# Transformer trunk with latent attention, state-space mixing and MLP layers

A Trainium2 kernel in Tile, and a series of changes to it. Each change is traced through the code, then its result is given.

The kernel carries 256 tokens of width 2048 through attention, state-space and MLP layers, with the residual held in SBUF as eight [128, 512] tiles. Weights stream through `Flow`, which loads units ahead of use and splits each into a float32r high part and a remainder, so that three matmuls per product recover most of fp32 precision. Products accumulate in PSUM banks drawn from the pools `acc`, `sm` and `yp`, ScalarE and VectorE evacuate them, and these two and GpSimd normalise and combine them in SBUF. In `ssm_body` a Python-side clock `at` with the helpers `when` and `small` decides where the small per-group steps are issued between the large products. Tile generates the semaphores, and a slot is reused only after every access to the tile before it.

## The inputs

The reference program's inputs, by name, type and shape:

~~~text
x: float32 [1, 256, 2048]
positions: int32 [1, 256]
mix_norm_g: float32 [2, 2048]
mlp_norm_g: float32 [2, 2048]
mlp_w_in: float32 [2, 2048, 8192]
mlp_w_out: float32 [2, 8192, 2048]
mla_w_in: float32 [1, 2048, 1088]
mla_q_norm_g: float32 [1, 512]
mla_w_uq: float32 [1, 512, 3072]
mla_kv_norm_g: float32 [1, 512]
mla_w_ukv: float32 [1, 512, 4096]
mla_qk_norm_q: float32 [1, 192]
mla_qk_norm_k: float32 [1, 192]
mla_w_o: float32 [1, 2048, 2048]
ssm_w_in: float32 [1, 2048, 10304]
ssm_conv_w: float32 [1, 4, 6144]
ssm_conv_b: float32 [1, 6144]
ssm_dt_bias: float32 [1, 64]
ssm_a_log: float32 [1, 64]
ssm_d: float32 [1, 64]
ssm_norm_g: float32 [1, 4096]
ssm_w_out: float32 [1, 4096, 2048]
~~~

## The kernel

This version passes the check below. Parts that the changes do not touch are left out, as marked.

~~~python
import math
from contextlib import ExitStack
import numpy as np
import concourse.bacc as bacc
import concourse.bass as bass
import concourse.tile as tile
from concourse import bass_utils, mybir
F32 = mybir.dt.float32
F32R = mybir.dt.float32r
I32 = mybir.dt.int32
AF = mybir.ActivationFunctionType
ALU = mybir.AluOpType
AX = mybir.AxisListType
PSUM = bass.MemoryType.PSUM
P = 128
S = 256
D = 2048
FF = 8192
EPS = 1e-6
HEADS = 16
UNITS = 8
HD = 192
GROUPS = 8
SCALE = HD ** -0.5
NEG = -1.0e30
LEAST = -3.0e38
MAGIC = 12582912.0
C_ID, C_G0, C_GQ, C_GK, C_MQ, C_TRI, C_SEL = 0, 128, 144, 336, 528, 656, 784
C_INV, C_DTB, C_ALOG, C_CW, C_CB, C_DSK, C_END = 848, 880, 944, 1008, 1200, 1248, 1312
# ... lines 30 to 40 left out
class Unit:
    def __init__(self, key, nk, n, loads, make):
        self.key, self.nk, self.n, self.loads, self.make = key, nk, n, loads, make
class Load:
    def __init__(self, pool, src):
        self.pool, self.src, self.tile = pool, src, None
class Flow:
    def __init__(self, nc, pools, seq, ahead):
        self.nc, self.pools, self.ahead = nc, pools, ahead
        self.units = [u for entry in seq for u in entry(self)]
        self.loaded, self.done, self.at = 0, 0, 0
        self.split = {}
    def fetch(self, ld, cuts=None, beside=None):
        n = ld.src.shape[-1]
        ld.tile = self.pools[ld.pool].tile([P, 1024], F32, tag=ld.pool, name=f"w{ld.pool}{self.loaded}")
# ... lines 56 to 59 left out
    def load(self, upto, cuts=None, beside=None):
        while self.loaded < min(upto, len(self.units)):
            for ld in self.units[self.loaded].loads:
                self.fetch(ld, cuts, beside)
            self.loaded += 1
    def halves(self, raw, n, step=None):
        nc = self.nc
        h = self.pools["wh"].tile([P, 1024], F32R, tag="wh", name=f"wh{self.done}")
        lo = self.pools["wl"].tile([P, 1024], F32R, tag="wl", name=f"wl{self.done}")
# ... lines 69 to 73 left out
    def narrow_halves(self, raw):
        nc = self.nc
        out = []
        for q, p in enumerate(("wh", "wl")):
            t = self.pools[p].tile([P, 1024], F32R, tag=p, name=f"{p}{self.done}")
# ... lines 79 to 84 left out
    def convert(self, upto):
        while self.done < min(upto, len(self.units)):
            self.load(self.done + 1)
            self.split[self.done] = self.units[self.done].make()
            self.done += 1
    def next(self, key):
        j, u = self.at, self.units[self.at]
        assert u.key == key, (u.key, key)
        self.load(j + 1 + self.ahead[0])
        self.convert(j + 1 + self.ahead[1])
        self.at += 1
        return u, self.split.pop(j)
    def more(self, key):
        return self.at < len(self.units) and self.units[self.at].key == key
    def piece(self, key):
        while True:
            u, (h, lo) = self.next(key)
# ... lines 102 to 105 left out
            if end:
                return
def classical(key, src, nk=4, n=512):
    def units(flow):
        out = []
        if n == 64:
# ... lines 112 to 118 left out
    return units
def part(key, src):
    def units(flow):
        ld = Load("raw", src)
        return [Unit(key, 2, 512, [ld], lambda: flow.halves(ld.tile, 1024))]
    return units
def seven(layer, p, src):
    state = {}
    def quarter(d, i, j):
        return src[2 * i + d // 2, 2 * p + j][:, (d % 2) * 1024:(d % 2) * 1024 + 1024]
    def unit(flow, name, d):
        nc = flow.nc
        st = state.setdefault(d, {})
# ... lines 132 to 149 left out
        def load(k, pool, q):
            st[k] = Load(pool, quarter(d, *q))
            return st[k]
# ... lines 153 to 157 left out
class Trunk:
    def __init__(self, tc, ctx, d, out):
        self.tc, self.nc, self.d, self.out = tc, tc.nc, d, out
        nc = self.nc
        pool = lambda name, bufs, **kw: ctx.enter_context(tc.tile_pool(name=name, bufs=bufs, **kw))
# ... lines 163 to 168 left out
        self.gb = pool("gb", 2)
        self.wp = {"raw": pool("raw", 6), "wh": pool("wh", 4), "wl": pool("wl", 4)}
        self.queue, self.pump = [], None
        self.nsm = 0
        self.uid = 0
    def name(self, s):
        self.uid += 1
        return f"{s}_{self.uid}"
    def banks(self, ctx, *sizes):
        pools = [ctx.enter_context(self.tc.tile_pool(name=name, bufs=n, space=PSUM, reuse_waits="tile"))
                 for name, n in zip(("acc", "sm", "yp"), sizes)]
        self.acc, self.sm, self.yp = pools + pools[-1:] * (3 - len(pools))
    def ps(self, pool, name):
        return pool.tile([P, 512], F32, tag=pool.name, name=self.name(name))
    def later(self, n, fn):
        self.queue.append([n, fn])
    def tick(self):
        ready = []
        for e in self.queue:
            e[0] -= 1
        ready = [e for e in self.queue if e[0] < 0]
        self.queue = [e for e in self.queue if e[0] >= 0]
        for e in ready:
            e[1]()
        if self.pump:
            self.pump()
    def drain(self):
        while self.queue:
            self.tick()
    def stat(self, n):
        return self.st.tile([P, 16], F32, tag="st", name=self.name("st"))[:, :n]
    def scratch(self):
        return self.s2.tile([P, 512], F32, tag="s2", name=self.name("s2"))
    def acc_tile(self):
        return self.ps(self.acc, "acc")
    def bank(self, wide=True):
        if wide == "acc":
            return self.acc_tile()
        self.nsm += 1
        if wide and self.nsm % 2:
            return self.ps(self.yp, "yp")
        return self.ps(self.sm, "sm")
    def ktile(self, pool, dt=F32R):
        return pool.tile([P, 4, 256], dt, tag=pool.name, name=self.name(pool.name))
    def rsqrt(self, ssq, n, width, eps=EPS, scale=None):
# ... lines 214 to 219 left out
        return r
    def square_sum(self, src, acc, scale=1.0):
        n = src.shape[-1]
        junk = self.scratch()
        self.nc.scalar.activation(junk[:, :n], src, AF.Square, scale=scale, accum_out=acc)
    def split_out(self, h, lo, src):
        self.nc.scalar.activation(h, src, AF.Copy)
        self.nc.vector.tensor_tensor(lo, src, h.bitcast(F32), ALU.subtract)
    def transposes(self, src, h, lo, t, wide=True):
        sl = slice(t * P, (t + 1) * P)
        self.transposed(src, h[:, :, sl], lo[:, :, sl], wide)
    def transposed(self, src, h, lo, wide=True):
        b = self.bank(wide)
        for j in range(4):
            self.nc.tensor.transpose(b[:, j * P:(j + 1) * P], src[:, j * P:(j + 1) * P], self.ident)
        self.split_out(h, lo, b.rearrange("p (k n) -> p k n", k=4))
    def block(self, keys, lhs, n=512, accs=None, first=True, last=True, mid=()):
        nc = self.nc
        if accs is None:
            accs = [self.acc_tile() for _ in range(2)]
        kt = 0
        for ik, key in enumerate(keys):
            for nk, wh, wl, end in self.flow.piece(key):
                en = last and ik == len(keys) - 1 and end
                for q in range(nk):
                    for t in range(2):
                        ah, al = lhs(kt + q, t)
                        nc.tensor.matmul(accs[t][:, :n], ah, wh[:, q, :], start=first and kt + q == 0, stop=False)
                        nc.tensor.matmul(accs[t][:, :n], al, wh[:, q, :], start=False, stop=False)
                for q in range(nk):
                    for t in range(2):
                        nc.tensor.matmul(accs[t][:, :n], lhs(kt + q, t)[0], wl[:, q, :], start=False, stop=en and q == nk - 1)
                kt += nk
                if not end:
                    for fn in mid:
                        fn()
            self.tick()
        return accs
    def products(self, accs, key, lhs, kt, first, last):
        nc = self.nc
        u, (h, lo) = self.flow.next(key)
        for q in range(2):
            k = 2 * kt + q
            wh, wl = h[:, q * 512:(q + 1) * 512], lo[:, q * 512:(q + 1) * 512]
            for t, b in enumerate(accs):
                ah, al = lhs(k, t)
                nc.tensor.matmul(b, ah, wh, start=first and q == 0, stop=False)
                nc.tensor.matmul(b, ah, wl, start=False, stop=False)
                nc.tensor.matmul(b, al, wh, start=False, stop=last and q == 1)
    def narrow_block(self, key, tiles, then, lag=1):
        nc = self.nc
        w = [t.rearrange("p (k n) -> p k n", n=P) for t in self.flow.next(key)[1]]
        acc = self.bank(False)
        for kt in range(16):
            for i in range(2):
                nc.tensor.matmul(acc[:, :256], w[kt // 8][:, kt % 8], tiles[kt // 4][i][:, kt % 4],
                                 start=kt == 0 and i == 0, stop=kt == 15 and i == 1)
        s = self.scratch()
        nc.vector.tensor_copy(s[:, :256], acc[:, :256])
        def fold():
            b = self.bank(False)
            for t in range(2):
                nc.tensor.matmul(b[:, t * 64:(t + 1) * 64], s[:, t * P:(t + 1) * P], self.cst[:, C_SEL:C_SEL + 64],
                                 start=True, stop=True)
            then(b)
        self.later(lag, fold)
        self.tick()
    def from_tiles(self, tiles, off=0):
        def lhs(kt, t):
            h, lo = tiles[(kt + off) // 4]
            sl = slice(t * P, (t + 1) * P)
            return h[:, (kt + off) % 4, sl], lo[:, (kt + off) % 4, sl]
        return lhs
    def boundary_begin(self, gain, by_tile=False):
        self.nx = {} if by_tile else [None] * 4
        self.by_tile = by_tile
        self.nx_ssq = self.stat(8)
        self.nx_gain = gain
    def gain_tile(self, src):
        t = self.gb.tile([P, 512], F32, tag="gb", name=self.name("gb"))
        self.nc.sync.dma_start(t, src)
        return t
    def finalize(self, nb, accs, wide=True):
        nc = self.nc
        g = self.gain_tile(self.nx_gain[nb])
# ... lines 305 to 321 left out
    def boundary_end(self):
        self.xT = self.nx
        self.set_rstd(self.nx_ssq)
# ... lines 325 to 334 left out
    def add_residual(self, nb, accs):
        for t in range(2):
            x = self.x[t][nb]
            self.nc.vector.tensor_tensor(x, accs[t], x, ALU.add)
    def start(self, seq):
        nc, d = self.nc, self.d
        self.flow = Flow(nc, self.wp, seq, (6, 3))
        cst = self.c.tile([P, C_END], F32, name="cst")
        self.cst = cst
        self.ident = cst[:, C_ID:C_ID + P]
        self.mhalf = self.c.tile([P, 16], F32, name="mhalf")
        warm = self.s2.tile([P, 512], F32R, tag="s2", name="warm")
# ... lines 347 to 355 left out
        def some_x():
            j, k = parts.pop(0)
            nc.sync.dma_start(raws[j][:, k], d["xT"][j][:, k])
# ... lines 359 to 362 left out
        self.pos = self.c.tile([P, 2], I32, name="pos")
        self.x = [[self.res.tile([P, 512], F32, name=f"x{t}{n}") for n in range(4)] for t in range(2)]
        self.rs_pool = [self.c.tile([P, 4], F32, name=f"rs{i}") for i in range(2)]
# ... lines 366 to 397 left out
    def mlp(self, layer, gain):
        with ExitStack() as ctx:
            self.banks(ctx, 4, 2, 2)
            mp = ctx.enter_context(self.tc.tile_pool(name="mlp", bufs=1, reuse_waits="tile"))
            for name, n in (("rx", 4), ("ry", 1)):
                self.flow.pools[name] = ctx.enter_context(self.tc.tile_pool(name=name, bufs=n, reuse_waits="tile"))
            self.flow.ahead = (4, 3)
            self.mlp_body(mp, layer, gain)
    def combinations(self, mp, xa):
        nc = self.nc
        f, S = {}, {}
        def whole(i, t):
            pool = "rx" if len(f) < 3 else "ry"
            f[i, t] = self.flow.pools[pool].tile([P, 1024], F32, tag=pool, name=self.name("xf"))
# ... lines 412 to 414 left out
        def put(name, src, pool):
            S[name] = [(self.ktile(self.xtp).rearrange("p a b -> p (a b)") if pool is None else
                        pool.tile([P, 1024], F32R, name=self.name("s" + name))).rearrange("p (k n) -> p k n", n=P)
                       for _ in range(2)]
            self.split_out(*[v.rearrange("p k n -> p (k n)") for v in S[name]], src)
        def less(out, a, b):
            nc.vector.tensor_tensor(out, a, b, ALU.subtract)
            return out
# ... lines 423 to 433 left out
        def three():
            put("N3", f[1, 0], None)
        return S, (one, two, three)
    def mlp_body(self, mp, layer, gain):
# ... lines 438 to 446 left out
        def relu(src, t):
            r = self.scratch()
            nc.scalar.activation(r, src, AF.Relu, scale=rs[t])
            return r
        def lhs_x(kt, t):
            return [v[:, kt % 8] for v in xa[kt // 8, t]]
        def lhs_u(pp):
            return self.from_tiles([us[pp, 0], us[pp, 1]])
# ... lines 455 to 459 left out
        def when(us, fn):
            due.append((at[0] + us, fn))
        def move(us):
            at[0] += us
            for e in [e for e in due if e[0] <= at[0]]:
                due.remove(e)
                e[1]()
        def turn(r, p, j, t, us):
            fn = hidden(r, p, j, t)
            at[1] = max(at[0] + us, at[1] + TR_GAP)
            due.append((at[1], lambda: fn(False)))
        def pair_of_banks(pool):
            return [pool.tile([P, 512], F32, tag=pool.name, name=self.name(pool.name)) for _ in range(2)]
        sub = lambda o, a, b: nc.vector.tensor_tensor(o, a, b, ALU.subtract)
        plus = lambda o, a, b: nc.vector.tensor_tensor(o, a, b, ALU.add)
        def relu_in_place(r, t):
            nc.scalar.activation(r, r, AF.Relu, scale=rs[t])
            return r
        def after(name, p):
            if name == "M1":
                v["m1"] = self.scratch()
                nc.scalar.activation(v["m1"], bank["M1"], AF.Copy)
            elif name in ("N5", "N6"):
                v[name] = p
                if v.get("N5") != p or v.get("N6") != p:
                    return
                w, c, e = (self.scratch() for _ in range(3))
                sub(w, bank["N6"], v["m1"])
                plus(c, bank["N5"], w)
                plus(w, bank["N7"], w)
                plus(e, bank["N7"], c)
                v["w"], v["c"] = w, c
                turn(relu_in_place(e, 1), p, 1, 1, TR[0])
            elif name == "N4":
                sub(v["w"], bank["N4"], v["w"])
                turn(relu_in_place(v["w"], 1), p, 0, 1, TR[1])
            elif name == "M2":
                plus(v["m1"], bank["M2"], v["m1"])
                turn(relu_in_place(v["m1"], 0), p, 0, 0, TR[2])
            elif name == "N3":
                plus(v["c"], bank["N3"], v["c"])
                turn(relu_in_place(v["c"], 0), p, 1, 0, TR[3])
# ... lines 502 to 505 left out
        for tok in tokens:
            key = (tok[0], layer) + tok[1:]
            if tok[0] == "s":
# ... lines 509 to 512 left out
                if count.setdefault(name, 0) % 4 == 0:
                    pool = self.sm if name == "N7" else self.acc
                    bank[name] = pool.tile([P, 512], F32, tag=pool.name, name=self.name("st"))
# ... lines 516 to 557 left out
        if gain is not None:
            self.boundary_end()
    def result(self, t, nb, cols, acc):
        x = self.x[t][nb][:, cols]
        self.nc.vector.tensor_tensor(x, acc[:, cols], x, ALU.add)
        self.nc.sync.dma_start(self.out[t * P:(t + 1) * P, nb * 512 + cols.start:nb * 512 + cols.stop], x)
    def last_block(self, keys, lhs):
        units = [(wh, wl) for key in keys for nk, wh, wl, end in self.flow.piece(key)]
        for t, cols in ((0, slice(0, 512)), (1, slice(0, 256)), (1, slice(256, 512))):
# ... lines 567 to 574 left out
    def rope_tables(self, mp):
        nc = self.nc
        self.cc = mp.tile([P, 4, 64], F32, name="cc")
        self.ss = mp.tile([P, 4, 64], F32, name="ss")
        posf = self.stat(2)
        nc.vector.tensor_copy(posf, self.pos)
        ang = mp.tile([P, 2, 2, 32], F32, name="ang")
        inv = self.cst[:, C_INV:C_INV + 32]
        raw = mp.tile([P, 2, 32], F32, name="angr")
        for t in range(2):
            nc.vector.tensor_scalar(raw[:, t], inv, posf[:, t:t + 1], None, ALU.mult)
        hi = mp.tile([P, 2, 32], F32R, name="angh")
# ... lines 587 to 590 left out
        tot = mp.tile([P, 128], F32, name="angs")
        pr = mp.tile([P, 128], F32, name="angp")
        rd = mp.tile([P, 128], F32, name="angq")
        def fraction(v, c=MAGIC):
            nc.vector.tensor_scalar(rd, v, c, c, ALU.add, ALU.subtract)
            nc.vector.tensor_tensor(v, v, rd, ALU.subtract)
# ... lines 597 to 631 left out
    def rope(self, mp, x):
        nc = self.nc
        m = x.shape[2]
        cc, ss = (v.rearrange("p (t h) f -> p t h f", t=2)[:, :, 0:m] for v in (self.cc, self.ss))
        a = mp.tile([P, 4, 64], F32, tag="ropea", name=self.name("ra"), bufs=1).rearrange("p (t h) f -> p t h f", t=2)[:, :, 0:m]
        b = mp.tile([P, 4, 64], F32, tag="ropeb", name=self.name("rb"), bufs=1).rearrange("p (t h) f -> p t h f", t=2)[:, :, 0:m]
        nc.gpsimd.tensor_tensor(a, x, cc, ALU.mult)
        nc.gpsimd.tensor_tensor(b[:, :, :, 0:32], x[:, :, :, 32:64], ss[:, :, :, 0:32], ALU.mult)
        nc.gpsimd.tensor_tensor(b[:, :, :, 32:64], x[:, :, :, 0:32], ss[:, :, :, 32:64], ALU.mult)
        nc.gpsimd.tensor_tensor(x, a, b, ALU.add)
# ... lines 642 to 656 left out
    def mla(self, gain):
        nc, d = self.nc, self.d
        with ExitStack() as ctx:
            mp = ctx.enter_context(self.tc.tile_pool(name="mla", bufs=1, reuse_waits="tile"))
            self.mla_body(mp, gain)
    def mla_body(self, mp, gain):
        nc, d = self.nc, self.d
        cq = [mp.tile([P, 4, 256], F32R, name=f"cq{i}") for i in range(2)]
        ckv = [mp.tile([P, 4, 256], F32R, name=f"ckv{i}") for i in range(2)]
        mask = mp.tile([P, 384], F32, name="mask")
# ... lines 667 to 678 left out
        kro = mp.tile([P, 2, 64], F32, name="kro")
        krss = mp.tile([P, 4], F32, name="krss")
        kraw = mp.tile([P, 2, 64], F32, name="kraw")
# ... lines 682 to 693 left out
        U = [dict() for _ in range(UNITS)]
        def s0q(u):
            U[u]["q"] = self.block([("uq", u)], cqT, n=384)
        def q_stats(u):
            accs = U[u]["q"]
            ssq = self.stat(4)
            for t in range(2):
                for h in range(2):
                    self.square_sum(accs[t][:, h * HD:(h + 1) * HD], ssq[:, 2 * t + h:2 * t + h + 1])
            U[u]["qr"] = self.rsqrt(ssq, 4, HD)
        def q_norm(u):
            accs, r = U[u]["q"], U[u]["qr"]
            qn = mp.tile([P, 2, 2 * HD], F32, tag="qn", name=f"qn{u}", bufs=2)
            for turned in (True, False):
                for t in range(2):
                    for h in range(2):
                        o, i, n = (256 + h * 64, P, 64) if turned else (h * P, 0, P)
                        nc.vector.scalar_tensor_tensor(qn[:, t, o:o + n], accs[t][:, h * HD + i:h * HD + i + n],
                                                       r[:, 2 * t + h:2 * t + h + 1], gq[:, i:i + n], ALU.mult, ALU.mult)
                if turned:
                    self.rope(mp, qn[:, :, 256:384].rearrange("p t (h f) -> p t h f", h=2))
            U[u]["qn"] = qn
        def s0kv(u, mid=()):
            accs = self.block([("ukv", u)], ckvT, mid=mid)
            v = mp.tile([P, 2, 2, P], F32, tag="v", name=f"v{u}", bufs=3)
            ssq, tot = self.stat(4), self.stat(4)
            for t in range(2):
                for h in range(2):
                    self.square_sum(accs[t][:, h * P:(h + 1) * P], ssq[:, 2 * t + h:2 * t + h + 1], scale=HD ** -0.5)
            nc.gpsimd.tensor_tensor(tot, ssq, krss, ALU.add)
            for t in range(2):
                nc.scalar.activation(v[:, t].rearrange("p h f -> p (h f)"), accs[t][:, 256:512], AF.Copy)
            U[u]["kv"], U[u]["kr"], U[u]["v"] = accs, self.rsqrt(tot, 4, 0), v
        def k_norm(u):
            accs, r = U[u]["kv"], U[u]["kr"]
            kn = mp.tile([P, 2, 2 * HD], F32, tag="kn", name=f"kn{u}", bufs=2)
            for t in range(2):
                for h in range(2):
                    rc = r[:, 2 * t + h:2 * t + h + 1]
                    nc.vector.scalar_tensor_tensor(kn[:, t, h * P:(h + 1) * P], accs[t][:, h * P:(h + 1) * P], rc, gk[:, 0:P],
                                                   ALU.mult, ALU.mult)
                    nc.scalar.activation(kn[:, t, 256 + h * 64:320 + h * 64], kro[:, t], AF.Copy, scale=rc)
            U[u]["kn"] = kn
        def s1(u, name):
            src = U[u][name + "n"]
            dst = self.ktile(self.xtp, F32)
            if name == "q":
                nc.gpsimd.memset(dst[64:128, 2], 0.0)
                nc.gpsimd.memset(dst[0:64, 3], 0.0)
            for i in range(2):
                b = self.bank()
                parts = 2 - i
                for j in range(parts):
                    for t in range(2):
                        o = j * 256 + t * P
                        k = (2 * i + j) * P
                        nc.tensor.transpose(b[:, o:o + P], src[:, t, k:k + P], self.ident)
                v = b[:, :parts * 256].rearrange("p (k n) -> p k n", k=parts)
                if i and name == "q":
                    for h in range(2):
                        r = slice(64 * h, 64 * h + 64)
                        nc.scalar.activation(dst[r, 2 + h], b[r, 0:256], AF.Copy)
                elif (i == 0) == (name == "q"):
                    nc.vector.tensor_copy(dst[:, 2 * i:2 * i + parts], v)
                else:
                    nc.scalar.activation(dst[:, 2 * i:2 * i + parts], v, AF.Copy)
            U[u][name + "T"] = dst
        def s2(u):
            qT, kT = U[u]["qT"], U[u]["kT"]
            p = self.ktile(self.xtp, F32).rearrange("p a b -> p (a b)")
            mx, nm, sm, rc = self.stat(4), self.stat(4), self.stat(4), self.stat(4)
            spans = ((0, P), (P, 384))
            for h in range(2):
                b = self.bank()
                q0, q1 = qT[:, h], qT[:, 2 + h]
                k0, k1 = kT[:, h], kT[:, 2]
                for o, n in ((0, P), (P, 256)):
                    nc.tensor.matmul(b[:, o:o + n], q0[:, o:o + P], k0[:, :n], start=True, stop=False)
                    nc.tensor.matmul(b[:, o:o + n], q1[:, o:o + P], k1[:, :n], start=False, stop=True)
                for i, (a, z) in enumerate(spans):
                    j = 2 * h + i
                    nc.vector.tensor_tensor_reduce(p[:, h * 384 + a:h * 384 + z], b[:, a:z], mask[:, a:z], 1.0, LEAST,
                                                   ALU.add, ALU.max, mx[:, j:j + 1])
                U[u]["nm"] = nc.vector.tensor_scalar(nm[:, 2 * h:2 * h + 2], mx[:, 2 * h:2 * h + 2], -SCALE, None, ALU.mult)
                for i, (a, z) in enumerate(spans):
                    j = 2 * h + i
                    v = p[:, h * 384 + a:h * 384 + z]
                    nc.scalar.activation(v, v, AF.Exp, bias=nm[:, j:j + 1], scale=SCALE, accum_out=sm[:, j:j + 1])
                nc.vector.reciprocal(rc[:, 2 * h:2 * h + 2], sm[:, 2 * h:2 * h + 2])
                for i, (a, z) in enumerate(spans):
                    j = 2 * h + i
                    nc.vector.tensor_scalar(p[:, h * 384 + a:h * 384 + z], p[:, h * 384 + a:h * 384 + z], rc[:, j:j + 1],
                                            None, ALU.mult)
            U[u]["p"] = p
# ... lines 788 to 799 left out
        def s4(u):
            pT, v = U[u]["pT"], U[u]["v"]
            b = self.bank()
            for h in range(2):
                o = h * 256
                nc.tensor.matmul(b[:, o:o + 256], v[:, 0, h], pT[:, h * 384:h * 384 + 256], start=True, stop=False)
                nc.tensor.matmul(b[:, o + P:o + 256], v[:, 1, h], pT[:, h * 384 + 256:h * 384 + 384], start=False, stop=True)
            h, lo = oT[u // 2]
            k = (u % 2) * 2
            self.split_out(h[:, k:k + 2], lo[:, k:k + 2], b.rearrange("p (k n) -> p k n", k=2))
            U[u].clear()
        lhs = self.from_tiles(oT)
        wo = lambda nb, qs: [("wo", q, nb) for q in qs]
        def wob(nb, q, accs=None):
            return self.block(wo(nb, [q]), self.from_tiles(oT, 4 * q), accs=accs, first=q == 0, last=q == 3)
# ... lines 815 to 826 left out
        for u in range(UNITS):
# ... lines 828 to 834 left out
            else:
                wob(0, 2, a0)
            if u:
                s4(u - 1)
            s2(u)
            if u + 2 < UNITS:
                with self.tc.issue_after(U[u]["nm"].ins):
                    q_norm(u + 2)
                s0kv(u + 2)
            elif u == UNITS - 2:
                wob(0, 1, a0)
            else:
                self.boundary_begin(gain, True)
                a1 = wob(1, 0)
            s3(u)
# ... lines 850 to 857 left out
        self.finalize(1, a1)
        for nb in (2, 3):
            self.finalize(nb, self.block(wo(nb, range(4)), lhs))
        self.boundary_end()
    def ssm(self, gain):
        with ExitStack() as ctx:
            self.banks(ctx, 4, 4)
            sp = ctx.enter_context(self.tc.tile_pool(name="ssm", bufs=1, reuse_waits="tile"))
            dp = ctx.enter_context(self.tc.tile_pool(name="cum", bufs=1, space=bass.MemoryType.DRAM))
            self.ssm_body(sp, dp, gain)
    def ssm_body(self, sp, dp, gain):
        nc, d, cst = self.nc, self.d, self.cst
        lhs_x = self.from_tiles(self.xT)
        xT, rs = self.xT, self.rs
        dt = sp.tile([P, 2, 64], F32, name="dt")
        cumT = sp.tile([P, 2, 64], F32, name="cumT")
        edge = sp.tile([P, 2, 64], F32, name="edge")
        cumD = dp.tile([32, 2 * S], F32, name="cumD")
        cb, fm, xg, xd, yT, ws = {}, {}, {}, {}, {}, {}
        waiting, ready, gated = [], set(), set()
        at, due = [0.0, 0.0], []
        count = [0]
        def when(us, fn):
            count[0] += 1
            due.append((at[0] + us, count[0], fn))
        def small(us, fn, gap=2.6):
            at[1] = max(at[0] + us, at[1] + gap)
            when(at[1] - at[0], fn)
        def move(us):
            at[0] += us
            while due and min(due)[0] <= at[0]:
                e = min(due)
                due.remove(e)
                e[2]()
# ... lines 892 to 894 left out
        def evac(accs):
            ev = []
            for t in range(2):
                e = self.scratch()
                nc.scalar.activation(e, accs[t], AF.Copy, scale=rs[t])
                ev.append(e)
            return ev
        def conv(ev, ct, dst, after, lag=5):
            def half(j):
                b = self.ps(self.sm, "sm")
                for k in range(2):
                    for t in range(2):
                        o = k * 256 + t * P
                        nc.tensor.transpose(b[:, o:o + P], ev[t][:, (2 * j + k) * P:(2 * j + k + 1) * P], self.ident)
                at[0] += 0.45
                a = self.scratch()
                for k in range(2):
                    c = ct + 2 * j + k
                    wc = lambda i: cst[:, C_CW + 4 * c + i:C_CW + 4 * c + i + 1]
                    v, o = b[:, k * 256:(k + 1) * 256], a[:, k * 256:(k + 1) * 256]
                    nc.scalar.activation(o, v, AF.Identity, bias=cst[:, C_CB + c:C_CB + c + 1], scale=wc(3))
                    for i in (2, 1, 0):
                        m = 3 - i
                        nc.vector.scalar_tensor_tensor(o[:, m:256], v[:, 0:256 - m], wc(i), o[:, m:256], ALU.mult, ALU.add)
                nc.scalar.activation(dst(j, a), a, AF.Silu)
                if j:
                    after()
            small(lag, lambda: half(0))
            small(lag, lambda: half(1), 4.0)
        def bc_done(name, i, accs):
            t = self.ktile(self.k4, F32)
            fm[name, i] = t
            def after():
                if ("B", i) in fm and ("C", i) in fm and name == "C":
                    for g in range(4 * i, 4 * i + 4):
                        small(7, lambda g=g: cb_group(g))
            conv(evac(accs), (32 if name == "B" else 40) + 4 * i,
                 lambda j, a: t[:, 2 * j:2 * j + 2].rearrange("p a b -> p (a b)"), after, 8)
        def cb_group(g):
            B, C = fm["B", g // 4][:, g % 4], fm["C", g // 4][:, g % 4]
            b = self.ps(self.sm, "sm")
            nc.tensor.matmul(b[:, 0:256], B[:, 0:P], C, start=True, stop=True)
            nc.tensor.matmul(b[:, 256:384], B[:, P:256], C[:, P:256], start=True, stop=True)
            at[0] += 0.65
            t = sp.tile([P, 3, P], F32, name=f"cb{g}")
            for i in range(2):
                nc.vector.tensor_tensor(t[:, i], b[:, 2 * i * P:2 * i * P + P], diagonal(), ALU.mult)
            nc.scalar.activation(t[:, 2], b[:, P:256], AF.Copy)
            cb[g] = t
        def dt_products():
            w = [t.rearrange("p (k n) -> p k n", n=P) for t in self.flow.next(("si", "dt", 0, 0))[1]]
            acc = self.ps(self.sm, "sm")
            for kt in range(16):
                for i in range(2):
                    nc.tensor.matmul(acc[:, :256], w[kt // 8][:, kt % 8], xT[kt // 4][i][:, kt % 4],
                                     start=kt == 0 and i == 0, stop=kt == 15 and i == 1)
            v = self.scratch()
            nc.vector.tensor_copy(v[:, :256], acc[:, :256])
            def fold():
                b = self.ps(self.sm, "sm")
                for t in range(2):
                    nc.tensor.matmul(b[:, t * 64:(t + 1) * 64], v[:, t * P:(t + 1) * P], cst[:, C_SEL:C_SEL + 64],
                                     start=True, stop=True)
                dt_chain(b)
            small(4, fold)
        def dt_chain(b):
            work = self.scratch()
            v, e, z, q = (work[:, i * P:(i + 1) * P].rearrange("p (t h) -> p t h", t=2) for i in range(4))
            for t in range(2):
                nc.vector.scalar_tensor_tensor(v[:, t], b[:, t * 64:(t + 1) * 64], rs[t], cst[:, C_DTB:C_DTB + 64],
                                               ALU.mult, ALU.add)
            more = self.scratch()
            s, la = (more[:, i * P:(i + 1) * P].rearrange("p (t h) -> p t h", t=2) for i in range(2))
            aneg = more[:, 256:320]
            nc.scalar.activation(e, v, AF.Abs)
            nc.scalar.activation(e, e, AF.Exp, scale=-1.0)
            nc.scalar.activation(aneg, cst[:, C_ALOG:C_ALOG + 64], AF.Exp)
            nc.vector.tensor_scalar(s, e, 2.0, None, ALU.add)
            nc.vector.reciprocal(s, s)
            nc.vector.tensor_tensor(s, s, e, ALU.mult)
            nc.vector.tensor_tensor(z, s, s, ALU.mult)
            nc.vector.tensor_scalar(q, z, 1.0 / 17, None, ALU.mult)
            for c in (15, 13, 11, 9, 7, 5, 3):
                nc.vector.scalar_tensor_tensor(q, q, 1.0 / c, z, ALU.add, ALU.mult)
            nc.vector.scalar_tensor_tensor(q, q, 1.0, s, ALU.add, ALU.mult)
            nc.vector.tensor_scalar(v, v, 0.0, None, ALU.max)
            nc.vector.scalar_tensor_tensor(dt, q, 2.0, v, ALU.mult, ALU.add)
            for t in range(2):
                nc.vector.scalar_tensor_tensor(la[:, t], dt[:, t], -1.0, aneg, ALU.mult, ALU.mult)
            ones = self.scratch()
            nc.gpsimd.memset(ones[:, 0:P], 1.0)
            keep = self.scratch()
            cum = keep[:64, 0:256]
            def cums():
                b = self.ps(self.sm, "sm")
                nc.tensor.matmul(b[:64, 0:P], la[:, 0], diagonal(), start=True, stop=True)
                nc.tensor.matmul(b[:64, P:256], la[:, 0], ones[:, 0:P], start=True, stop=False)
                nc.tensor.matmul(b[:64, P:256], la[:, 1], diagonal(), start=False, stop=True)
                at[0] += 0.7
                nc.scalar.activation(cum, b[:64, 0:256], AF.Copy)
                nc.scalar.dma_start(cumD.rearrange("a (b s) -> (a b) s", b=2), cum)
                small(2, back)
            def back():
                b = self.ps(self.sm, "sm")
                for t in range(2):
                    nc.tensor.transpose(b[:, t * 64:(t + 1) * 64], cum[:, t * P:(t + 1) * P], self.ident[:64, :64])
                nc.tensor.matmul(b[:, 128:192], ones[:, 0:P], la[:, 0], start=True, stop=True)
                at[0] += 0.4
                nc.vector.tensor_copy(cumT.rearrange("p t h -> p (t h)"), b[:, 0:128])
                for t in range(2):
                    nc.vector.tensor_tensor(edge[:, t], b[:, 128:192], cumT[:, t], ALU.subtract)
                nc.scalar.activation(edge[:, 0], edge[:, 0], AF.Exp)
                nc.scalar.activation(edge[:, 1], edge[:, 1], AF.Exp, scale=-1.0)
                nc.vector.tensor_tensor(edge[:, 0], edge[:, 0], dt[:, 0], ALU.mult)
            small(15, cums)
        def x_done(g, accs):
            fmx = [None, None]
            ev = evac(accs)
            xg[g], xd[g] = [None, None], [None, None]
            def dst(j, a):
                fmx[j] = a
                return a
            def back(t):
                b = self.ps(self.sm, "sm")
                for k in range(4):
                    o = (k % 2) * 256 + t * P
                    nc.tensor.transpose(b[:, k * P:(k + 1) * P], fmx[k // 2][:, o:o + P], self.ident)
                at[0] += 0.45
                x = sp.tile([P, 512], F32, tag="xtm", name=f"xtm{g}_{t}", bufs=XTM)
                nc.scalar.activation(x, b, AF.Copy)
                w = sp.tile([P, 512], F32, tag="xd", name=f"xd{g}_{t}", bufs=XD)
                nc.vector.tensor_tensor(heads_of(w), heads_of(x), spread(dt[:, t], g), ALU.mult)
                xg[g][t], xd[g][t] = x, w
                if t == 0:
                    xw = self.scratch()
                    nc.gpsimd.tensor_tensor(heads_of(xw), heads_of(x), spread(edge[:, 0], g), ALU.mult)
                    small(6, lambda: across(xw))
                nc.gpsimd.tensor_tensor(heads_of(x), heads_of(x), spread(cst[:, C_DSK:C_DSK + 64], g), ALU.mult)
                if t:
                    waiting.append(g)
                    if len(waiting) == 1:
                        heads(g)
            def across(xw):
                b = self.ps(self.sm, "sm")
                nc.tensor.matmul(b, cb[g][:, 2], xw, start=True, stop=True)
                at[0] += 0.9
                far = self.scratch()
                nc.vector.tensor_tensor(heads_of(far), heads_of(b), spread(edge[:, 1], g), ALU.mult)
                nc.gpsimd.tensor_tensor(xg[g][1], xg[g][1], far, ALU.add)
            def after():
                small(10, lambda: back(0))
                small(10, lambda: back(1))
            conv(ev, 4 * g, dst, after)
        def heads(g):
            cm = []
            for i in range(4):
                m = sp.tile([P, 2, 2, P], F32, tag="cm", name=f"cm{g}_{i}", bufs=4)
                nc.sync.dma_start(m.rearrange("p a t n -> p (a t n)"), cumD[4 * g + i:4 * g + i + 1].to_broadcast([P, 2 * S]))
                cm.append(m)
            def exponent(i):
                for k in range(2):
                    for t in range(2):
                        h = 8 * g + 2 * i + k
                        nc.scalar.activation(cm[i][:, k, t], cm[i][:, k, t], AF.Relu, bias=cumT[:, t, h:h + 1], scale=-1.0)
            def decay():
                for m in cm:
                    nc.scalar.activation(m, m, AF.Exp, scale=-1.0)
                scores = cb[g][:, 0:2].rearrange("p t n -> p (t n)").unsqueeze(1).to_broadcast([P, 2, 2 * P])
                for m in cm:
                    v = m.rearrange("p a t n -> p a (t n)")
                    nc.vector.tensor_tensor(v, v, scores, ALU.mult)
                small(10, product)
            def product():
                y = [self.ps(self.yp, "y") for t in range(2)]
                for t in range(2):
                    for i in range(8):
                        o = slice(i * 64, (i + 1) * 64)
                        for r in (slice(0, 64), slice(64, 128)):
                            nc.tensor.matmul(y[t][r, o], cm[i // 2][:, i % 2, t, r], xd[g][t][:, o], start=True, stop=True)
                at[0] += 1.8
                at[1] = max(at[1], at[0])
                for t in range(2):
                    nc.vector.tensor_tensor(xg[g][t], xg[g][t], y[t], ALU.add)
                waiting.pop(0)
                if waiting:
                    heads(waiting[0])
                def done():
                    ready.add(g)
                    gate(g)
                when(2, done)
            for i in range(4):
                when(3 + 2.2 * i, lambda i=i: exponent(i))
            when(11, decay)
# ... lines 1088 to 1094 left out
        def gate(g):
# ... lines 1096 to 1115 left out
            small(10, lambda: turn(1))
            small(12, lambda: gated.add(g))
        done = {"B": lambda i, a: bc_done("B", i, a), "C": lambda i, a: bc_done("C", i, a), "x": x_done, "z": z_done}
        accs = None
        for tok in ssm_plan():
            kind = tok[0]
            if kind == "dt":
                dt_products()
                move(3.9)
            elif kind == "o":
                _, i, nb, o = tok
                if o == 0:
                    assert 2 * i in gated and 2 * i + 1 in gated, (tok, at[0], gated)
                    out = [self.acc_tile() for _ in range(2)]
                self.products(out, ("so", i, nb, o), self.from_tiles(yT_of(yT, i)), o, o == 0, o == 3)
                if o == 3:
                    self.add_residual(nb, out)
                move(2.72)
            else:
                _, name, i, o = tok
                if o == 0:
                    accs = [self.acc_tile() for _ in range(2)]
                self.products(accs, ("si", name, i, o), lhs_x, o, o == 0, o == 7)
                if o % 2:
                    self.tick()
                if o == 7:
                    done[name](i, accs)
                move(2.72)
        while due:
            assert at[0] < 1e6
            move(max(0.0, min(due)[0] - at[0]))
        assert len(gated) == GROUPS
        self.boundary_begin(gain, True)
        for pair in ((0, 1), (2, 3)):
            accs = {}
            for nb in pair:
                accs[nb] = self.block([("so", 6, nb)], self.from_tiles(yT_of(yT, 3)), last=False)
            for nb in pair:
                self.block([("so", 7, nb)], self.from_tiles([yT[7]]), accs=accs[nb], first=False)
                self.finalize(nb, accs[nb], False)
        self.boundary_end()
def yT_of(yT, i):
    return [yT[2 * i], yT[2 * i + 1]]
XTM, XD = 6, 4
# ... lines 1160 to 1172 left out
X_AT = (1, 2, 3, 3)
SSM_ORDER = ["B0", "dt0", "C0", "x0", "x1", "B1", "C1", "z0", "z1", "x2", "x3", "o0", "z2", "z3", "x4", "x5", "o1",
             "z4", "z5", "x6", "x7", "o201", "z6", "z7", "o223"]
B12 = "raw"
WARM = 7
LATE5 = ()
TR = (10, 8, 7, 7, 5)
TR_GAP = 4
PAUSE = 2.7
# ... lines 1182 to 1286 left out
def pieces(w, n=512):
    K, N = w.shape
    return np.ascontiguousarray(w.reshape(K // 512, 4, P, N // n, n).transpose(0, 3, 2, 1, 4)).reshape(K // 512, N // n, P, 4 * n)
def narrow(w):
    return np.ascontiguousarray(w.reshape(16, P, 64).transpose(1, 0, 2)).reshape(P, 1024)
def rows(v, n):
    return np.ascontiguousarray(np.broadcast_to(v.reshape(-1, 1, n), (v.size // n, P, n)))
def kernel(x, positions, mix_norm_g, mlp_norm_g, mlp_w_in, mlp_w_out,
# ... lines 1295 to 1333 left out
    d = {k: nc.dram_tensor(k, v.shape, I32 if k == "pos" else F32, kind="ExternalInput").ap() for k, v in a.items()}
    out = nc.dram_tensor("out", (S, D), F32, kind="ExternalOutput").ap()
# ... lines 1336 to 1340 left out
~~~

## The check

Each version is built for the chip and then run in the instruction-level simulator with its race detector on. The run must end, and the outputs must be finite and agree with the reference within bounds. A version can fail by a data race (a PSUM bank conflict among them), a semaphore race, a deadlock, NaN or inf, wrong values, a read of memory that it has not written, or a refusal by the build. The simulator fills memory that was never written with NaN and refuses most reads of bytes that still belong to an earlier tile. Tile gives a tile its slot at its first write; tiles of one tag take their slots in the order in which the code first writes them, while other ready work may be reordered; a deadlock over slots is found when the kernel is built.

## Change 1, to the kernel above

This one passes the check and is taken as given; some later changes start from it.

~~~diff
--- before.py
+++ after.py
@@ -177,7 +177,7 @@
     def banks(self, ctx, *sizes):
         pools = [ctx.enter_context(self.tc.tile_pool(name=name, bufs=n, space=PSUM, reuse_waits="tile"))
                  for name, n in zip(("acc", "sm", "yp"), sizes)]
-        self.acc, self.sm, self.yp = pools + pools[-1:] * (3 - len(pools))
+        self.acc, self.sm, self.yp = pools * 3 if len(pools) == 1 else pools
     def ps(self, pool, name):
         return pool.tile([P, 512], F32, tag=pool.name, name=self.name(name))
     def later(self, n, fn):
@@ -704,14 +704,13 @@
         def q_norm(u):
             accs, r = U[u]["q"], U[u]["qr"]
             qn = mp.tile([P, 2, 2 * HD], F32, tag="qn", name=f"qn{u}", bufs=2)
-            for turned in (True, False):
-                for t in range(2):
-                    for h in range(2):
-                        o, i, n = (256 + h * 64, P, 64) if turned else (h * P, 0, P)
-                        nc.vector.scalar_tensor_tensor(qn[:, t, o:o + n], accs[t][:, h * HD + i:h * HD + i + n],
-                                                       r[:, 2 * t + h:2 * t + h + 1], gq[:, i:i + n], ALU.mult, ALU.mult)
-                if turned:
-                    self.rope(mp, qn[:, :, 256:384].rearrange("p t (h f) -> p t h f", h=2))
+            for t in range(2):
+                for h in range(2):
+                    rc = r[:, 2 * t + h:2 * t + h + 1]
+                    for o, i, n in ((h * P, 0, P), (256 + h * 64, P, 64)):
+                        nc.vector.scalar_tensor_tensor(qn[:, t, o:o + n], accs[t][:, h * HD + i:h * HD + i + n], rc,
+                                                       gq[:, i:i + n], ALU.mult, ALU.mult)
+            self.rope(mp, qn[:, :, 256:384].rearrange("p t (h f) -> p t h f", h=2))
             U[u]["qn"] = qn
         def s0kv(u, mid=()):
             accs = self.block([("ukv", u)], ckvT, mid=mid)
@@ -774,7 +773,7 @@
                     j = 2 * h + i
                     nc.vector.tensor_tensor_reduce(p[:, h * 384 + a:h * 384 + z], b[:, a:z], mask[:, a:z], 1.0, LEAST,
                                                    ALU.add, ALU.max, mx[:, j:j + 1])
-                U[u]["nm"] = nc.vector.tensor_scalar(nm[:, 2 * h:2 * h + 2], mx[:, 2 * h:2 * h + 2], -SCALE, None, ALU.mult)
+                nc.vector.tensor_scalar(nm[:, 2 * h:2 * h + 2], mx[:, 2 * h:2 * h + 2], -SCALE, None, ALU.mult)
                 for i, (a, z) in enumerate(spans):
                     j = 2 * h + i
                     v = p[:, h * 384 + a:h * 384 + z]
@@ -838,8 +837,7 @@
                 s4(u - 1)
             s2(u)
             if u + 2 < UNITS:
-                with self.tc.issue_after(U[u]["nm"].ins):
-                    q_norm(u + 2)
+                q_norm(u + 2)
                 s0kv(u + 2)
             elif u == UNITS - 2:
                 wob(0, 1, a0)
@@ -861,7 +859,7 @@
         self.boundary_end()
     def ssm(self, gain):
         with ExitStack() as ctx:
-            self.banks(ctx, 4, 4)
+            self.banks(ctx, 4, 2, 2)
             sp = ctx.enter_context(self.tc.tile_pool(name="ssm", bufs=1, reuse_waits="tile"))
             dp = ctx.enter_context(self.tc.tile_pool(name="cum", bufs=1, space=bass.MemoryType.DRAM))
             self.ssm_body(sp, dp, gain)
@@ -899,7 +897,7 @@
                 nc.scalar.activation(e, accs[t], AF.Copy, scale=rs[t])
                 ev.append(e)
             return ev
-        def conv(ev, ct, dst, after, lag=5):
+        def conv(ev, ct, dst, after):
             def half(j):
                 b = self.ps(self.sm, "sm")
                 for k in range(2):
@@ -919,8 +917,8 @@
                 nc.scalar.activation(dst(j, a), a, AF.Silu)
                 if j:
                     after()
-            small(lag, lambda: half(0))
-            small(lag, lambda: half(1), 4.0)
+            small(2.5, lambda: half(0))
+            small(2.5, lambda: half(1), 4.0)
         def bc_done(name, i, accs):
             t = self.ktile(self.k4, F32)
             fm[name, i] = t
@@ -929,7 +927,7 @@
                     for g in range(4 * i, 4 * i + 4):
                         small(7, lambda g=g: cb_group(g))
             conv(evac(accs), (32 if name == "B" else 40) + 4 * i,
-                 lambda j, a: t[:, 2 * j:2 * j + 2].rearrange("p a b -> p (a b)"), after, 8)
+                 lambda j, a: t[:, 2 * j:2 * j + 2].rearrange("p a b -> p (a b)"), after)
         def cb_group(g):
             B, C = fm["B", g // 4][:, g % 4], fm["C", g // 4][:, g % 4]
             b = self.ps(self.sm, "sm")
@@ -956,7 +954,7 @@
                     nc.tensor.matmul(b[:, t * 64:(t + 1) * 64], v[:, t * P:(t + 1) * P], cst[:, C_SEL:C_SEL + 64],
                                      start=True, stop=True)
                 dt_chain(b)
-            small(4, fold)
+            small(3, fold)
         def dt_chain(b):
             work = self.scratch()
             v, e, z, q = (work[:, i * P:(i + 1) * P].rearrange("p (t h) -> p t h", t=2) for i in range(4))
@@ -1006,7 +1004,7 @@
                 nc.scalar.activation(edge[:, 0], edge[:, 0], AF.Exp)
                 nc.scalar.activation(edge[:, 1], edge[:, 1], AF.Exp, scale=-1.0)
                 nc.vector.tensor_tensor(edge[:, 0], edge[:, 0], dt[:, 0], ALU.mult)
-            small(15, cums)
+            small(8, cums)
         def x_done(g, accs):
             fmx = [None, None]
             ev = evac(accs)
@@ -1042,8 +1040,8 @@
                 nc.vector.tensor_tensor(heads_of(far), heads_of(b), spread(edge[:, 1], g), ALU.mult)
                 nc.gpsimd.tensor_tensor(xg[g][1], xg[g][1], far, ALU.add)
             def after():
-                small(10, lambda: back(0))
-                small(10, lambda: back(1))
+                small(7, lambda: back(0))
+                small(7, lambda: back(1))
             conv(ev, 4 * g, dst, after)
         def heads(g):
             cm = []
@@ -1063,9 +1061,9 @@
                 for m in cm:
                     v = m.rearrange("p a t n -> p a (t n)")
                     nc.vector.tensor_tensor(v, v, scores, ALU.mult)
-                small(10, product)
+                small(8, product)
             def product():
-                y = [self.ps(self.yp, "y") for t in range(2)]
+                y = [self.ps(self.sm, "y") for t in range(2)]
                 for t in range(2):
                     for i in range(8):
                         o = slice(i * 64, (i + 1) * 64)
@@ -1126,7 +1124,7 @@
                 _, i, nb, o = tok
                 if o == 0:
                     assert 2 * i in gated and 2 * i + 1 in gated, (tok, at[0], gated)
-                    out = [self.acc_tile() for _ in range(2)]
+                    out = [self.ps(self.yp, "so") for _ in range(2)]
                 self.products(out, ("so", i, nb, o), self.from_tiles(yT_of(yT, i)), o, o == 0, o == 3)
                 if o == 3:
                     self.add_residual(nb, out)
~~~

## Change 2, on top of change 1

~~~diff
--- before.py
+++ after.py
@@ -1067,8 +1067,7 @@
                 for t in range(2):
                     for i in range(8):
                         o = slice(i * 64, (i + 1) * 64)
-                        for r in (slice(0, 64), slice(64, 128)):
-                            nc.tensor.matmul(y[t][r, o], cm[i // 2][:, i % 2, t, r], xd[g][t][:, o], start=True, stop=True)
+                        nc.tensor.matmul(y[t][:, o], cm[i // 2][:, i % 2, t], xd[g][t][:, o], start=True, stop=True)
                 at[0] += 1.8
                 at[1] = max(at[1], at[0])
                 for t in range(2):
~~~

In `product`, one matmul per head over all 128 columns of `cm` and all partitions of `y[t]` replaces two matmuls over 64-partition halves. Two things are to be checked: whether each single matmul writes every element of `y[t][:, o]` that the two halves wrote, and whether its `start=True` leaves intact the finished columns of other heads in the same bank.

`cm[i // 2][:, i % 2, t]` is a 128 × 128 stationary operand, and stationary column c produces output partition c. The version it starts from sent columns 0–63 to `y[t][0:64, o]` and columns 64–127 to `y[t][64:128, o]`, each contracted over all 128 partitions with the same moving operand `xd[g][t][:, o]`. The single call has 128 columns, so it writes the same 128 × 64 elements with the same sums. Eight heads of 64 columns fill the 512 columns that the add into `xg[g][t]` reads.

The output now spans all four quadrants of the bank, and `start=True` acts on each of them. The Trainium skill's PSUM page states that such a matmul clears only the has_written bits there, and that data it does not write stays readable. Every head is a group of one matmul, `start=True, stop=True`, on columns that no other head writes. No later matmul accumulates onto a finished head, so its cleared bits are never consulted, and all eight results stand until VectorE reads them.

Verdict: it passes the check.

Result: the version passed the check.

## Change 3, to the kernel above

~~~diff
--- before.py
+++ after.py
@@ -266,6 +266,31 @@
                 nc.tensor.matmul(b, ah, wh, start=first and q == 0, stop=False)
                 nc.tensor.matmul(b, ah, wl, start=False, stop=False)
                 nc.tensor.matmul(b, al, wh, start=False, stop=last and q == 1)
+    def products_rows(self, accs, key, lhs, kt, first, last):
+        nc = self.nc
+        u, (h, lo) = self.flow.next(key)
+        for q in range(2):
+            k = 2 * kt + q
+            wh, wl = h[:, q * 512:(q + 1) * 512], lo[:, q * 512:(q + 1) * 512]
+            ops = [lhs(k, t) for t in range(2)]
+            pairs = [[(a, wh), (a, wl), (al, wh)] for a, al in ops]
+            for i in range(3):
+                for n, (t, r) in enumerate(((0, 0), (1, 1), (0, 1), (1, 0))):
+                    a, w = pairs[t][i]
+                    sl = slice(64 * r, 64 * r + 64)
+                    nc.tensor.matmul(accs[t], a[sl], w[sl], start=first and q == 0 and i == 0 and n < 2,
+                                     stop=last and q == 1 and i == 2 and n >= 2)
+    def products_cols(self, accs, key, lhs, kt, first, last):
+        nc = self.nc
+        u, (h, lo) = self.flow.next(key)
+        for q in range(2):
+            k = 2 * kt + q
+            wh, wl = h[:, q * 512:(q + 1) * 512], lo[:, q * 512:(q + 1) * 512]
+            for t, b in enumerate(accs):
+                ah, al = lhs(k, t)
+                for i, (a, w) in enumerate(((ah, wh), (ah, wl), (al, wh))):
+                    for r in (slice(0, 64), slice(64, 128)):
+                        nc.tensor.matmul(b[r], a[:, r], w, start=first and q == 0 and i == 0, stop=last and q == 1 and i == 2)
     def narrow_block(self, key, tiles, then, lag=1):
         nc = self.nc
         w = [t.rearrange("p (k n) -> p k n", n=P) for t in self.flow.next(key)[1]]
@@ -1135,7 +1160,8 @@
                 _, name, i, o = tok
                 if o == 0:
                     accs = [self.acc_tile() for _ in range(2)]
-                self.products(accs, ("si", name, i, o), lhs_x, o, o == 0, o == 7)
+                run = {("z", 1): self.products_rows}.get((name, i), self.products)
+                run(accs, ("si", name, i, o), lhs_x, o, o == 0, o == 7)
                 if o % 2:
                     self.tick()
                 if o == 7:
~~~

This change adds `products_rows` and `products_cols`, and runs the `z` products of index 1 through `products_rows`, which splits each contraction into two 64-row halves accumulated in one bank. Two things are to be checked: whether matmuls from different row halves never write the bank of `accs[t]` at the same time, and whether `start` and `stop` mark the first and last matmul of each `accs[t]`.

`sl` cuts each contraction into partitions 0–63 and 64–127, which are two row tiles of the PE array. For `i` = 0 the inner loop issues (0, 0), (1, 1), (0, 1), (1, 0). The first matmul writes `accs[0]` from rows 0–63 and the third writes `accs[0]` from rows 64–127, both over all 128 partitions and 512 columns of one bank. Between them stands only a matmul on `accs[1]`.

The Trainium skill's TensorE page states that matmuls on different row groups run concurrently. Its PSUM page states that different row tiles may not write one bank at the same time, and that software must synchronise them. Being issued later on PE is no such wait, and no semaphore orders the third matmul after the first. Their writes to the bank race in the first `z` product of index 1.

The flags are right: `n < 2` starts `accs[0]` at (0, 0) and `accs[1]` at (1, 1), and `n >= 2` stops each at its last matmul. They mark accumulation and order nothing. `products_cols` is never called.

Verdict: it fails with a data race.

Result: the version failed with a data race.

~~~text
PsumBankConflict: PSUM bank conflict (core 0): PE WRITE(acc_775_10356) and the earlier PE WRITE(acc_775_10356) both use PSUM bank 2, partitions 0-31, and nothing orders them: the earlier instruction is PE instruction #5212 and engine PE is only synchronized with PE instructions through #5167. PSUM collision: two Tensor Engine matmuls from different row tiles (stationary operands at SBUF partitions 0 and 64, tiling mode 64x128) write the same PSUM bank quadrant (partitions 0-127 and 0-127) without ordering. The PE array runs different row tiles of one tiling mode concurrently; on trn2 this is NRT error 1004 (PSUM_COLLISION) at 4 or more fp32 columns per matmul and silently wrong sums at 1-2 columns. Order the two with a semaphore wait, or put them on different banks. (neuron-cc's scheduler fences such pairs, in a pass concourse does not run; Tile serializes the accesses to each PSUM bank.)
[cut]
~~~

## Change 4, on top of change 1

~~~diff
--- before.py
+++ after.py
@@ -704,13 +704,14 @@
         def q_norm(u):
             accs, r = U[u]["q"], U[u]["qr"]
             qn = mp.tile([P, 2, 2 * HD], F32, tag="qn", name=f"qn{u}", bufs=2)
-            for t in range(2):
-                for h in range(2):
-                    rc = r[:, 2 * t + h:2 * t + h + 1]
-                    for o, i, n in ((h * P, 0, P), (256 + h * 64, P, 64)):
-                        nc.vector.scalar_tensor_tensor(qn[:, t, o:o + n], accs[t][:, h * HD + i:h * HD + i + n], rc,
-                                                       gq[:, i:i + n], ALU.mult, ALU.mult)
-            self.rope(mp, qn[:, :, 256:384].rearrange("p t (h f) -> p t h f", h=2))
+            for turned in (True, False):
+                for t in range(2):
+                    for h in range(2):
+                        o, i, n = (256 + h * 64, P, 64) if turned else (h * P, 0, P)
+                        nc.vector.scalar_tensor_tensor(qn[:, t, o:o + n], accs[t][:, h * HD + i:h * HD + i + n],
+                                                       r[:, 2 * t + h:2 * t + h + 1], gq[:, i:i + n], ALU.mult, ALU.mult)
+                if turned:
+                    self.rope(mp, qn[:, :, 256:384].rearrange("p t (h f) -> p t h f", h=2))
             U[u]["qn"] = qn
         def s0kv(u, mid=()):
             accs = self.block([("ukv", u)], ckvT, mid=mid)
@@ -736,9 +737,6 @@
         def s1(u, name):
             src = U[u][name + "n"]
             dst = self.ktile(self.xtp, F32)
-            if name == "q":
-                nc.gpsimd.memset(dst[64:128, 2], 0.0)
-                nc.gpsimd.memset(dst[0:64, 3], 0.0)
             for i in range(2):
                 b = self.bank()
                 parts = 2 - i
~~~

This change makes `q_norm` write and rotate the rope columns of `qn` before the remaining columns, and removes the two `memset` calls on `dst` in `s1`. Two things are to be checked: whether `rope` and the transposes in `s1` read only columns of `qn` already written, and whether every partition of `qT[:, 2 + h]` that `s2` reads holds a written, correct value.

With `turned` true the loop writes columns 256 to 383 of `qn` for both `t` and both `h`, and `rope` receives exactly `qn[:, :, 256:384]`. The second pass writes columns 0 to 255. Only then does `U[u]["qn"] = qn` hand the tile on to `s1`, whose transposes read 128 columns from 0, 128 and 256. All 384 are written first in code, and Tile orders the reads behind them, so this place holds.

`dst` has four blocks of 256 columns. For `q`, `i` = 0 fills blocks 0 and 1 on every partition. At `i` = 1, `r = slice(64 * h, 64 * h + 64)` limits block 2 to partitions 0–63 and block 3 to 64–127. With the `memset` calls gone, the opposite halves have no writer and keep the bytes of an earlier `xtp` tile.

`s2` takes `q1 = qT[:, 2 + h]` on all 128 partitions. At `h` = 0 the second matmul reads partitions 64–127 of block 2, and the simulator refuses it. On a chip those stale values would multiply head 1's keys in `k1` and corrupt head 0's scores.

Verdict: it reads memory that it has not written, or goes out of bounds.

Result: the version read memory that it had not written, or went out of bounds.

~~~text
RuntimeError: Attempt to read data for sbuf tensor xt_111_984 (id: 220) accessed memory that's potentially conflicting with
  - xt_7_143 (line 212, 
~~~
